# A change to a kernel

A Trainium2 kernel in raw Bass. Each change is traced through the code before it is run; then its result is given, and at the end why.

## The inputs

From the reference program:

~~~python
D_MODEL = 1024
BATCH = 1
SEQ = 256
DEPTH = 1
DEC_BATCH = 1
DEC_SEQ = 64
PAST_LEN = 256
CHUNK = 64
A_HEADS = 8
A_HEAD_DIM = 64
A_WIDTH = A_HEADS * A_HEAD_DIM
A_PAST_CHUNKS = 8
A_BAND = (A_PAST_CHUNKS + 1) * CHUNK
A_MAX_REL = 256
MLP_CHUNK = 128
MLP_GROUPS = 8
MLP_WIDTH = 512
MLP_GROUP_DIM = MLP_WIDTH // MLP_GROUPS
N_IN = 3 * A_WIDTH + 2 * MLP_WIDTH + 2 * D_MODEL
SPLIT_POINTS = (A_WIDTH, 2 * A_WIDTH, 3 * A_WIDTH, 3 * A_WIDTH + MLP_WIDTH,
                3 * A_WIDTH + 2 * MLP_WIDTH, 3 * A_WIDTH + 2 * MLP_WIDTH + D_MODEL)
N_EXPERTS = 64
TOP_K = 8
N_GROUPS = 8
TOPK_GROUPS = 4
EXPERT_DIM = 256
SHARED_DIM = 256
ROUTED_SCALE = 2.5
MOE_BLOCK = 256
PLE_DIM = 256
ALPHA = (2 * DEPTH) ** 0.25
BETA = (8 * DEPTH) ** -0.25
LN_EPS = 1e-5
kernel_name = 'streaming_hybrid_chunkattn_gmlp_moe_step'
~~~

The reference program's inputs, by name, type and shape:

~~~text
x_prompt: float32 [1, 256, 1024]
x_sample: float32 [1, 64, 1024]
cache_attn_k: float32 [1, 1, 256, 8, 64]
cache_attn_v: float32 [1, 1, 256, 8, 64]
p_prompt: float32 [1, 1, 256, 256]
p_sample: float32 [1, 1, 64, 256]
ln_in_g: float32 [1024]
ln_in_b: float32 [1024]
w_in: float32 [1, 1024, 4608]
attn_rel_bias: float32 [1, 8, 513]
mlp_ln_g: float32 [1, 512]
mlp_ln_b: float32 [1, 512]
mlp_w_s: float32 [1, 8, 128, 128]
mlp_b_s: float32 [1, 8, 128]
w_branch_a: float32 [1, 512, 1024]
w_branch_b: float32 [1, 512, 1024]
w_out: float32 [1, 1024, 1024]
ln1_g: float32 [1, 1024]
ln1_b: float32 [1, 1024]
router_w: float32 [1, 1024, 64]
router_bias: float32 [1, 64]
exp_w1: float32 [1, 64, 1024, 256]
exp_w3: float32 [1, 64, 1024, 256]
exp_w2: float32 [1, 64, 256, 1024]
shared_w1: float32 [1, 1024, 256]
shared_w3: float32 [1, 1024, 256]
shared_w2: float32 [1, 256, 1024]
ln2_g: float32 [1, 1024]
ln2_b: float32 [1, 1024]
ple_w_gate: float32 [1, 1024, 1024]
ple_w_proj: float32 [1, 256, 1024]
~~~

## The kernel

This version passes the check below. Parts that the changes do not touch are left out, as marked.

~~~python
from contextlib import ExitStack
import concourse.bass as bass
from concourse import mybir
F32 = mybir.dt.float32
F32R = mybir.dt.float32r
BF16 = mybir.dt.bfloat16
I32 = mybir.dt.int32
ALU = mybir.AluOpType
ACT = mybir.ActivationFunctionType
AX = mybir.AxisListType
ds = bass.ds
P = 128
ROWS = (128, 128, 64)
PAIRED = (128, 128, 128)
TOK = sum(ROWS)
# ... lines 16 to 21 left out
def trunk_step(nc, x_prompt, x_sample, cache_k, cache_v, p_prompt, p_sample, ln_in_g, ln_in_b, w_in,
# ... lines 23 to 26 left out
    D = x_prompt.shape[2]
    KD = D // P
# ... lines 29 to 32 left out
    NE = router_w.shape[2]
# ... lines 34 to 42 left out
    PEXP = 2 * KD * HID + 2 * D
# ... lines 44 to 51 left out
    with ExitStack() as ctx:
        def sb(name, shape, dt=F32):
            return ctx.enter_context(nc.sbuf_tensor(name, shape, dt))
        def sem(name):
            return ctx.enter_context(nc.semaphore(name))
        ring = sb("expert_ring", [P, 2 * 2 * PEXP])
        z = sb("z", [P, ZT * TOK])
        xs = sb("xs", [P, 3, D])
        parts = sb("parts", [P, 2 * 3 * D], F32R)
        xT = parts[:, 0:2 * KD * TOK].rearrange("p (h k t) -> p h k t", h=2, k=KD)
# ... lines 62 to 69 left out
        ident = sb("ident", [P, P])
# ... lines 71 to 73 left out
        stats = sb("stats", [P, 3, 2, 6])
        meanvar = sb("meanvar", [P, 3, 2])
        vareps = sb("vareps", [P, 3])
        std = sb("std", [P, 3])
        rstd = sb("rstd", [P, 3])
# ... lines 79 to 82 left out
        shift = sb("shift", [P, 3])
        lnincol = sb("lnincol", [P, 2, KD])
# ... lines 85 to 90 left out
        PS = ctx.enter_context(nc.psum_tensor("PS", [P, 8, 512], F32))
        def early(at, *shape, rows=P):
# ... lines 93 to 95 left out
            v = ring[0:rows, at:at + n]
# ... lines 97 to 117 left out
        lninrow = early(22016, P, rows=2 * KD)
# ... lines 119 to 123 left out
        yT = xs[:, :, :].rearrange("p t d -> p (t d)")[:, 0:KD * TOK].rearrange("p (k t) -> p k t", k=KD)
        outrows = PS[:, 0:6, :].rearrange("p (t b) s -> p t (b s)", t=3)
        def zv(at, n):
            return z[:, at:at + n]
        lnvec = zv(5376, 2 * D).rearrange("p (a d) -> p a d", a=2)
        hsT = zv(3584, 2 * TOK).rearrange("p (a t) -> p a t", a=2)
        rw = zv(640, KD * NE).rearrange("p (k e) -> p k e", k=KD)
        rbias = zv(1152, NE)
        rtemp = [zv(1280 + 192 * i, 192).rearrange("p (a e) -> p a e", a=3) for i in range(8)]
        score, sel, msel, replaced, maskf, wt, wres, gmax = rtemp
        rsmall = zv(1280 + 8 * 192, 192).rearrange("p (a e) -> p a e", a=3)
# ... lines 135 to 141 stand in the diff
        accT = zv(4224, KD * TOK).rearrange("p (k t) -> p k t", k=KD)
        mean_w = zv(6784, P)
        ln2row = z[0:2 * KD, 6912:6912 + P]
        keep = ZT * TOK - 1600
        pos = zv(keep, 3 * (NE + 8)).rearrange("p (a e) -> p a e", a=3)
        attrs = zv(keep + 216, 3 * (NE + 4) * 5 // 2).bitcast(BF16).rearrange("p (a e f) -> p a e f", a=3, f=5)
        pick_bf = zv(keep + 1178, 3 * 4 * SLOTS // 2).bitcast(BF16).rearrange("p (t s) -> p t s", t=3)
        slots = zv(keep + 726, 4).rearrange("p (j f) -> p j f", j=2)
        iota_slot = zv(keep + 730, SLOTS)
        iota_tok = zv(keep + 794, TP)
        wr1 = wr[:, 1, :, :].rearrange("p k c -> p (k c)")
        sharedT = [wr1[:, TOK * k:TOK * (k + 1)] for k in range(6)] + [zv(3136, TOK), zv(7040, TOK)]
# ... lines 154 to 162 left out
        pleT = xs[:, :, :].rearrange("p t d -> p (t d)")[:, 0:KD * TOK].rearrange("p (k t) -> p k t", k=KD)
        GT = TOK + 2
# ... lines 165 to 167 left out
        squares = ring[:, 3 * PEXP + KD * GT:3 * PEXP + KD * (GT + TOK)].rearrange("p (a t) -> p a t", a=KD)
# ... lines 169 to 175 left out
        RW = PAD + REL
        rel_dram = nc.dram_tensor("rel_rows", (HEADS, RW), F32, kind="Internal")
        x_loaded = [sem(f"x_loaded{t}") for t in range(3)]
        lnin_loaded = sem("lnin_loaded")
# ... lines 180 to 185 stand in the diff
        mlpvec_loaded = sem("mlpvec_loaded")
        bs_loaded = sem("bs_loaded")
        rel_loaded = sem("rel_loaded")
        rel_padded = sem("rel_padded")
# ... lines 190 to 209 left out
        ln_done = sem("ln_done")
        xT_ps = sem("xT_ps")
        xT_ready = sem("xT_ready")
# ... lines 213 to 217 left out
        xT_high = sem("xT_high")
# ... lines 219 to 286 left out
        scat_ps = sem("scat_ps")
        acc_added = sem("acc_added")
        acc_last = sem("acc_last")
# ... lines 290 to 297 stand in the diff
        var_ps = sem("var_ps")
        std2_ready = sem("std2_ready")
        offset_high = sem("offset_high")
        x2_high = sem("x2_high")
        x2_low = sem("x2_low")
# ... lines 303 to 306 left out
        gate_used = sem("gate_used")
# ... lines 308 to 312 left out
        MEAN_BANK, VAR_BANK = 5, 6
# ... lines 314 to 318 left out
        BRANCH_ORDER = (0, 2, 1, 3, 4, 6, 5, 7)
# ... lines 320 to 324 left out
        WL = 32
# ... lines 326 to 331 left out
        def _(sp):
            for t in range(2):
                sp.dma_start(xs[:, t, :], x_prompt[0, P * t:P * (t + 1), :]).then_inc(x_loaded[t], 16)
            sp.dma_start(xs[0:ROWS[2], 2, :], x_sample[0]).then_inc(x_loaded[2], 16)
# ... lines 336 to 445 left out
        def _(pool):
            pool.memset(ident[:, :], 0.0).then_inc(const_zero, 1)
# ... lines 448 to 452 left out
            pool.affine_select(out=ident[:, :], in_=ident[:, :], compare_op=ALU.not_equal, fill=1.0, base=0,
                               pattern=[[-1, P]], channel_multiplier=1)
            pool.affine_select(out=tri[:, :], in_=tri[:, :], compare_op=ALU.is_gt, fill=0.0, base=0,
# ... lines 456 to 458 left out
            def low_half(raw, part, signal):
                part = part.rearrange("p h (k n) -> p h k n", k=4)
                pool.tensor_tensor(part[:, 1, :, :], raw, part[:, 0, :, :].bitcast(F32), ALU.subtract).then_inc(signal, 1)
# ... lines 462 to 472 left out
            for par in range(2):
                pool.wait_ge(w_low, 12 * par + 8)
                toeplitz(prob1[:, 4 * par:4 * par + 4, :], P, par, 256, PAD + 256 - P)
                pool.wait_ge(w_low, 12 * par + 12)
# ... lines 477 to 483 stand in the diff
            pool.wait_ge(ws_loaded, 16)
            pool.affine_select(out=ws, in_=ws, compare_op=ALU.is_ge, fill=0.0, base=0,
                               pattern=[[0, 8], [-1, P]], channel_multiplier=1).then_inc(wsmask_ready, 1)
# ... lines 487 to 490 left out
            pool.dma_start(new_v_prompt[0, 0].rearrange("(a p) h d -> p a (h d)", p=P), v_tok[:, 0:2, :]).then_inc(kv_stored, 16)
            pool.dma_start(new_v_sample[0, 0].rearrange("p h d -> p (h d)"), v_tok[0:ROWS[2], 2, :]).then_inc(kv_stored, 16)
            pool.wait_ge(weight_ready, 1)
# ... lines 494 to 500 stand in the diff
            pool.iota(iota_slot, pattern=[[1, SLOTS]], base=0, channel_multiplier=0, allow_small_or_imprecise_dtypes=True)
            pool.iota(iota_tok, pattern=[[1, TP]], base=0, channel_multiplier=0, allow_small_or_imprecise_dtypes=True)
            for t in range(3):
# ... lines 504 to 507 left out
            pool.tensor_tensor(rparts[:, 1, :, :], rw, rparts[:, 0, :, :].bitcast(F32), ALU.subtract).then_inc(router_low, 1)
# ... lines 509 to 514 left out
            pool.tensor_tensor(xrows[:, 1, 0, :, :], xs[:, 0, :].rearrange("p (c k) -> p k c", k=KD),
                               xrows[:, 0, 0, :, :].bitcast(F32), ALU.subtract).then_inc(xrows_ready, 1)
            pool.memset(mean_w, 1.0 / D)
            pool.wait_ge(acc_scaled, 3)
            pool.wait_ge(shared_copied, KD)
            pool.wait_ge(pick_bf_ready, 3)
            pool.tensor_tensor(accT[:, 0:6, :], accT[:, 0:6, :], wr1[:, 0:6 * TOK].rearrange("p (k t) -> p k t", k=6), ALU.add)\
# ... lines 522 to 533 stand in the diff
                    low_half(gate_w[half][:, :, P * tile:P * (tile + 1)], split[:, 2 * (tile % 2) + half, :, :], gate_low)
        @block.scalar
        def _(act):
            for i, v in enumerate((ln_in_g, ln_in_b)):
                act.dma_start(lninrow[KD * i:KD * (i + 1), :], v.rearrange("(k p) -> k p", k=KD)).then_inc(lnin_loaded, 16)
# ... lines 539 to 544 left out
            def high(tile, half, load, reused, place=None):
                place = (tile if place is None else place) % 4
                act.wait_ge(w_loaded[place // 2], load)
                if reused:
                    act.wait_ge(half_used, 2 * (tile - 2) + half + 1)
                c = place // 2
                raw = wr[:, c, 4 * half:4 * half + 4, P * (place % 2):P * (place % 2) + P]
# ... lines 552 to 578 stand in the diff
                src = PS[:, b:b + 2, :].rearrange("p b (k s) -> p (b k) s", k=4)[:, :, 0:ROWS[t]]
                nc.scalar.activation(xT[:, 0, :, cols(t)], src, ACT.Copy).then_inc(ready, 1)
            with act.Fori(0, FIRST_STEPS) as i:
                for b in range(4):
                    tile = 4 * i + b
                    for half in range(2):
                        high(tile + 2, half, WL * (i + 1) + WL * (b // 2), True, b + 2)
# ... lines 586 to 591 left out
            def high_next(tile):
                for half in range(2):
                    high(tile + 2, half, WL * ((tile + 2) // 4 + 1), True)
# ... lines 595 to 605 left out
            for i in range(1, 4 * (CHUNK_STEPS - FIRST_STEPS)):
# ... lines 607 to 611 left out
                if 2 <= i < 13:
# ... lines 613 to 617 left out
                    for h in {10: (0, 1), 11: (2, 3, 4), 12: (5, 6, 7)}.get(i, (2 * ((i - 2) % 4), 2 * ((i - 2) % 4) + 1)):
                        last = nc.scalar.activation(pr[:, h, :], pr[:, h, :], ACT.Exp, bias=snegmax[0:n, t, h:h + 1],
# ... lines 620 to 629 left out
            def attention_high(j):
                act.wait_ge(oa_ps, j + 1)
                nc.scalar.activation(xT[:, 0, JW + j, :], PS[:, 7 if j % 2 == 0 else 3, 0:TOK], ACT.Copy).then_inc(oa_high, 1)
# ... lines 633 to 637 left out
            nc.scalar.activation(xT[:, 0, 0:JW, :], obT, ACT.Copy).then_inc(ob_high, 1)
# ... lines 639 to 645 left out
            def high_m(i):
                act.wait_ge(half_used, 2 * BRANCH_T + (KD if i < 4 else 2 * KD))
                act.wait_ge(branch_free, 4 + i + 1)
                nc.scalar.activation(xT[:, 0, BRANCH_ORDER[i], :], mT[:, BRANCH_ORDER[i], :], ACT.Copy).then_inc(m_high, 1)
            for u in range(KD):
                for half in range(2):
                    high(BRANCH_T + u + 2, half, WL * ((BRANCH_T + u + 2) // 4 + 1), True)
# ... lines 653 to 657 left out
            for tile in range(OUT_T + 2, OUT_T + KD):
                for half in range(2):
                    high(tile, half, WL * (tile // 4 + 1), True)
# ... lines 661 to 674 left out
            for tile in range(SHARED_T, SHARED_T + 2):
                for half in range(2):
                    high(tile, half, WL * (tile // 4 + 1), True)
# ... lines 678 to 681 left out
            for t in range(3):
                act.wait_ge(x1T_ready, t + 1)
                src = PS[:, 2 * t:2 * t + 2, :].rearrange("p b (k s) -> p (b k) s", k=4)[:, :, 0:ROWS[t]]
                nc.scalar.activation(accT[:, :, cols(t)], src, ACT.Copy, scale=ALPHA).then_inc(acc_scaled, 1)
            act.wait_ge(logits_ps, 1)
            nc.scalar.activation(scoreT[0:NE, :], PS[0:NE, 6, 0:TOK], ACT.Sigmoid).then_inc(score_sig, 1)
            for tile in range(SHARED_T + 2, SHARED_T + 4):
                for half in range(2):
                    high(tile, half, WL * (tile // 4 + 1), True)
# ... lines 691 to 696 left out
            for t in range(3):
                x = xs[0:ROWS[t], t, :].rearrange("p (c k) -> p k c", k=KD)
# ... lines 699 to 714 left out
            def expert_step(n, last=False):
# ... lines 716 to 726 left out
                def high(j, half):
                    act.wait_ge(y_ps, 4 * n + 2 * j + half + 1)
                    nc.scalar.activation(ysplit[:, j, 0, 512 * half:512 * half + 512], PS[:, 5 + half, :], ACT.Copy)\
                        .then_inc(y_high, 1)
# ... lines 731 to 742 left out
                high(0, 0)
                high(0, 1)
                high(1, 0)
                high(1, 1)
# ... lines 747 to 751 left out
            def high_gate(tile, half, used=0):
                if used:
                    act.wait_ge(gate_used, used)
# ... lines 755 to 765 left out
            for k in range(KD):
                act.wait_ge(centred_x2, k + 1)
                nc.scalar.activation(gateT[:, 0, k, 0:TOK], accT[:, k, :], ACT.Identity, scale=ln2col[:, 0, k:k + 1]).then_inc(x2_high, 1)
                nc.scalar.activation(squares[:, k, :], accT[:, k, :], ACT.Square).then_inc(squared, 1)
# ... lines 770 to 772 left out
            nc.scalar.activation(stdT, PS[:, VAR_BANK, 0:TOK], ACT.Sqrt, bias=epscol[:, 0:1]).then_inc(std2_ready, 1)
# ... lines 774 to 779 left out
            for tile in range(KD):
# ... lines 781 to 784 left out
                nc.scalar.activation(sgT[:, tile, 0:TOK], sgT[:, tile, 0:TOK], ACT.Sigmoid, bias=sgT[:, tile, TOK:TOK + 1]).then_inc(gate_sig, 1)
# ... lines 786 to 792 left out
        def _(dve):
            steps = {dve_step: 0, dve_last_step: 0}
            own = [dve_step]
            def step(ins):
                ins.then_inc(own[0], 1)
                steps[own[0]] += 1
                return steps[own[0]]
            def after(n):
                dve.wait_ge(own[0], n)
            def norm_statistics(x, width, rows_ready=None):
                halves = width // 512
                for t in range(3):
                    if rows_ready:
                        dve.wait_ge(rows_ready, t + 1)
                    for h in range(halves):
                        ins = nc.vector.bn_stats(stats[0:ROWS[t], t, h, :], x[0:ROWS[t], t, 512 * h:512 * h + 512])
                    done = step(ins)
                after(done)
                for t in range(3):
                    done = step(nc.vector.bn_aggr(meanvar[0:ROWS[t], t, :], stats[0:ROWS[t], t, 0:halves, :].rearrange("p a b -> p (a b)")))
                after(done)
                nc.vector.tensor_scalar(vareps[:, :], meanvar[:, :, 1], EPS, None, ALU.add).then_inc(var_ready, 1)
            def centre(x, vec, t, src=None):
                src = x if src is None else src
                return step(nc.vector.scalar_tensor_tensor(
                    out=x[0:ROWS[t], t, :], in0=src[0:ROWS[t], t, :], scalar=meanvar[0:ROWS[t], t, 0:1],
                    in1=vec[0:ROWS[t], 0, :], op0=ALU.subtract, op1=ALU.mult))
            def inverse_std(n):
                dve.wait_ge(std_ready, n)
                return step(nc.vector.reciprocal(rstd[:, :], std[:, :]))
            def scale(x, vec, t):
                nc.vector.scalar_tensor_tensor(
                    out=x[0:ROWS[t], t, :], in0=x[0:ROWS[t], t, :], scalar=rstd[0:ROWS[t], t:t + 1],
                    in1=vec[0:ROWS[t], 1, :], op0=ALU.mult, op1=ALU.add).then_inc(ln_done, 1)
            def norm(x, src, width, vec, loaded, n, rows_ready):
# ... lines 828 to 832 left out
                after(inverse)
                scale(x, vec, 0)
                last = centre(x, vec, 2, src)
                after(centred)
                scale(x, vec, 1)
                after(last)
                scale(x, vec, 2)
            def low(tile, half, place=None):
# ... lines 841 to 845 left out
                nc.vector.tensor_tensor(parts[:, 1, :, :], raw, parts[:, 0, :, :].bitcast(F32), ALU.subtract).then_inc(w_low, 1)
            def low_xT(high_sem, ready, bank):
                for t in range(3):
                    dve.wait_ge(high_sem, t + 1)
                    b = bank(t)
                    src = PS[:, b:b + 2, :].rearrange("p b (k s) -> p (b k) s", k=4)[:, :, 0:ROWS[t]]
# ... lines 852 to 894 stand in the diff
            for c in range(2):
                dve.wait_ge(prep_ps, c + 1)
                nc.vector.tensor_copy(ckT[:, :, P * c:P * (c + 1)], PS[:, 6 + c, :].rearrange("p (j s) -> p j s", j=4))\
# ... lines 898 to 907 left out
            after(step(nc.vector.memset(prob0[64:P, :, 64:P], MASKED)))
            def scores(pr, ps, t):
                nc.vector.scalar_tensor_tensor(out=pr, in0=ps, scalar=SCALE, in1=pr, op0=ALU.mult, op1=ALU.add)\
# ... lines 911 to 921 left out
            for w in range(2):
# ... lines 923 to 928 left out
                for par in range(2):
                    nc.vector.scalar_tensor_tensor(
                        out=probs[:, 4 * par + 2 * w:4 * par + 2 * w + 2, :], in0=PS[0:DH, 4 + 2 * par:6 + 2 * par, 0:TOK],
                        scalar=SCALE, in1=probs[:, 4 * par + 2 * w:4 * par + 2 * w + 2, :], op0=ALU.mult, op1=ALU.add)\
                        .then_inc(score_ready, 1)
            group = ((prob1, P), (prob0, P), (probs, DH))
            def maximum(place):
                t = GROUP_ORDER[place]
                pr, n = group[t]
                m = step(nc.vector.tensor_reduce(smax[0:n, t, :], pr, AX.X, ALU.max))
                after(m)
                nc.vector.tensor_scalar(snegmax[0:n, t, :], smax[0:n, t, :], -1.0, None, ALU.mult).then_inc(negmax_ready, 1)
            def divide(place):
# ... lines 942 to 948 left out
                after(step(ins))
                nc.vector.tensor_tensor(pr, pr, srec[0:n, t, :].unsqueeze(2).to_broadcast([n, HEADS, pr.shape[2]]), ALU.mult)\
                    .then_inc(prob_ready, 1)
            dve.wait_ge(score_ready, 6)
            for i in range(1, 4 * (CHUNK_STEPS - FIRST_STEPS)):
# ... lines 954 to 964 left out
                if i >= 13:
                    dve.wait_ge(mlpvec_loaded, 32)
                    centred = centre(vn, mlpvec, i - 13)
                    if i == 13:
                        after(inverse_std(4))
                    after(centred)
                    scale(vn, mlpvec, i - 13)
# ... lines 972 to 979 left out
            def attention_out(j):
                dve.wait_ge(oa_high, j + 1)
                nc.vector.tensor_tensor(xT[:, 1, JW + j, :], PS[:, 7 if j % 2 == 0 else 3, 0:TOK], xT[:, 0, JW + j, :].bitcast(F32),
                                        ALU.subtract).then_inc(oa_ready, 1)
# ... lines 984 to 986 left out
            nc.vector.tensor_tensor(mixed[:, :, 0:2 * P].rearrange("p g (t s) -> p g t s", t=2),
                                    PS[:, 0:4, 0:2 * P].rearrange("p g (t s) -> p g t s", t=2),
                                    bs_rows.unsqueeze(2).to_broadcast([P, 4, 2, P]), ALU.add)
            nc.vector.tensor_tensor(mixed[:, :, 2 * P:TOK], PS[:, 0:4, 2 * P:TOK], bs_rows[:, :, 0:64], ALU.add).then_inc(mix_taken, 1)
            dve.wait_ge(gelu_u, 1)
            dve.wait_ge(mix_taken, 1)
            nc.vector.tensor_tensor(obT, mixed, obT, ALU.mult).then_inc(mix_ready, 1)
# ... lines 994 to 997 left out
            nc.vector.tensor_tensor(xT[:, 1, 0:JW, :], obT, xT[:, 0, 0:JW, :].bitcast(F32), ALU.subtract).then_inc(ob_low, 1)
# ... lines 999 to 1003 left out
            def low_m(i):
                dve.wait_ge(m_high, i + 1)
                m = BRANCH_ORDER[i]
                nc.vector.tensor_tensor(xT[:, 1, m, :], mT[:, m, :], xT[:, 0, m, :].bitcast(F32), ALU.subtract).then_inc(m_low, 1)
            for u in range(KD):
# ... lines 1009 to 1017 left out
                for half in range(2):
                    tile, bank = BRANCH_ORDER[2 * (u % 4) + half], 2 * (u % 4) + half
                    ga, gb = zt[:, GATE_A[tile], :], zt[:, GB0 + tile, :]
                    dve.wait_ge(half_used, 2 * (BRANCH_T + u) + half + 1)
                    if u < 4:
                        nc.vector.tensor_tensor(gb, PS[:, bank, 0:TOK], gb, ALU.mult).then_inc(first_taken, 1)
                    else:
                        after(step(nc.vector.tensor_tensor(ga, PS[:, bank, 0:TOK], ga, ALU.mult)))
                        nc.vector.tensor_tensor(mT[:, tile, :], ga, gb, ALU.add).then_inc(branch_free, 1)
# ... lines 1027 to 1029 left out
            for o in range(KD):
# ... lines 1031 to 1034 left out
                nc.vector.scalar_tensor_tensor(out=woT[:, o, :], in0=yT[:, o, :], scalar=ALPHA, in1=PS[:, o % 4, 0:TOK],
                                               op0=ALU.mult, op1=ALU.add).then_inc(out_free, 1)
            norm(xs, outrows, D, lnvec, (route_loaded, 64), 5, out_ps)
# ... lines 1038 to 1041 left out
            def stage(f):
                done = [step(f(t, ROWS[t])) for t in range(3)]
                after(done[-1])
# ... lines 1045 to 1047 left out
            stage(lambda t, n: nc.vector.tensor_tensor(sel[0:n, t, :], PS[0:n, 7, NE * t:NE * (t + 1)], rbias[0:n, :], ALU.add))
            stage(lambda t, n: nc.vector.tensor_copy(score[0:n, t, :], PS[0:n, 7, NE * t:NE * (t + 1)]))
            for t in range(3):
# ... lines 1051 to 1053 left out
                m = step(last)
            after(m)
            stage(lambda t, n: nc.vector.tensor_tensor(rsmall[0:n, t, 0:8], gmax[0:n, t, 0:64:8], gmax[0:n, t, 1:64:8], ALU.add))
# ... lines 1057 to 1060 left out
            stage(lambda t, n: nc.vector.tensor_scalar(rsmall[0:n, t, 48:56], rsmall[0:n, t, 32:40], 1.5 * MASKED, MASKED,
                                                       ALU.is_ge, ALU.mult))
            stage(lambda t, n: nc.vector.tensor_tensor(
                msel[0:n, t, :].rearrange("p (g i) -> p g i", g=GROUPS), sel[0:n, t, :].rearrange("p (g i) -> p g i", g=GROUPS),
                rsmall[0:n, t, 48:56].unsqueeze(2).to_broadcast([n, GROUPS, PER_GROUP]), ALU.add))
# ... lines 1066 to 1071 left out
            stage(lambda t, n: nc.vector.tensor_tensor(wt[0:n, t, :], maskf[0:n, t, :], score[0:n, t, :], ALU.mult))
            stage(lambda t, n: nc.vector.tensor_reduce(rsmall[0:n, t, 60:61], wt[0:n, t, :], AX.X, ALU.add))
            stage(lambda t, n: nc.vector.reciprocal(rsmall[0:n, t, 61:62], rsmall[0:n, t, 60:61]))
            stage(lambda t, n: nc.vector.tensor_scalar(wt[0:n, t, :], wt[0:n, t, :], rsmall[0:n, t, 61:62], ROUTED_SCALE,
                                                       ALU.mult, ALU.mult))
            def shared_hidden(m):
                dve.wait_ge(shared_silu, m + 1)
                dve.wait_ge(half_used, 2 * SHARED_T + 2 * m + 6)
                nc.vector.tensor_tensor(hsT[:, m, :], hsT[:, m, :], PS[:, 2 + m, 0:TOK], ALU.mult).then_inc(shared_hid, 1)
            shared_hidden(0)
            dve.wait_ge(pos_ps, 1)
            stage(lambda t, n: nc.vector.scalar_tensor_tensor(out=wres[0:n, t, :], in0=PS[0:n, 7, NE * t:NE * (t + 1)], scalar=1.0,
                                                              in1=maskf[0:n, t, :], op0=ALU.add, op1=ALU.mult))
            stage(lambda t, n: nc.vector.tensor_scalar(pos[0:n, t, 0:NE], wres[0:n, t, :], -1.0, None, ALU.add))
            stage(lambda t, n: nc.vector.tensor_scalar(pos[0:n, t, NE:NE + 8], wres[0:n, t, 0:8], -1.0 - SLOTS, None, ALU.add))
            after(step(nc.vector.tensor_copy(pos[64:P, 2, :], pos[0:64, 2, :])))
            shared_hidden(1)
            after(step(nc.vector.tensor_reduce(rounds_f[:, 0:1], PS[0:1, 7, 3 * NE:4 * NE], AX.X, ALU.max)))
            dve.wait_ge(const_ready, 2)
            after(step(nc.vector.tensor_scalar(round_gt[:, :], round_thr[:, :], rounds_f[:, 0:1], None, ALU.is_lt)))
            after(step(nc.vector.tensor_reduce(rounds_f[:, 1:2], round_gt[:, :], AX.X, ALU.add)))
# ... lines 1093 to 1100 left out
            def slot_values():
                for e in range(2):
                    h = slice(64 * e, 64 * e + 64)
                    ps = PS[h, 4, 0:20].rearrange("p (j f) -> p j f", j=2)
                    nc.vector.tensor_reduce(slots[h, :, 0], ps[:, :, 5 * e:5 * e + 3], AX.X, ALU.add).then_inc(slots_ready, 1)
                    nc.vector.tensor_reduce(slots[h, :, 1], ps[:, :, 5 * e + 3:5 * e + 5], AX.X, ALU.add).then_inc(slots_ready, 1)
            picks(0, pick, pick_ready, PAIRED)
            for t in range(1, 3):
                dve.wait_ge(xrows_high, t + 1)
                x = xs[0:ROWS[t], t, :].rearrange("p (c k) -> p k c", k=KD)
                low = xrows[0:P, 1, 1, :, :] if t == 1 else xrows[64:P, 0, 2, :, :]
                nc.vector.tensor_tensor(low, x, xrows[0:ROWS[t], 0, t, :, :].bitcast(F32), ALU.subtract).then_inc(xrows_ready, 1)
            for i in range(3):
                for at, k in ((0, NE), (NE, 4)):
                    for t in range(3):
                        done = step(nc.vector.tensor_copy(attrs[0:ROWS[t], t, at:at + k, i], wt[0:ROWS[t], t, 0:k]))
                after(done)
                if i < 2:
                    stage(lambda t, n: nc.vector.tensor_tensor(wt[0:n, t, :], wt[0:n, t, :], attrs[0:n, t, 0:NE, i], ALU.subtract))
# ... lines 1120 to 1126 left out
            def expert_step(n, expert, last=False):
# ... lines 1128 to 1132 left out
                for j in range(2):
                    dve.wait_ge(silu_done, 2 * n + j + 1)
                    nc.vector.scalar_tensor_tensor(out=hid[:, j, :], in0=PS[:, 2 + j, HID:2 * HID],
                                                   scalar=slots[:, j, 0:1], in1=act_h[:, j, :],
                                                   op0=ALU.mult, op1=ALU.mult).then_inc(hid_ready, 1)
                for j in range(2):
# ... lines 1139 to 1142 left out
                    for half in range(2):
                        dve.wait_ge(y_high, 4 * n + 2 * j + half + 1)
                        c = slice(512 * half, 512 * half + 512)
                        nc.vector.tensor_tensor(ysplit[:, j, 1, c], PS[:, 5 + half, :], ysplit[:, j, 0, c].bitcast(F32),
                                                ALU.subtract).then_inc(y_low, 1)
                for q in range(KD):
                    dve.wait_ge(scat_ps, KD * n + q + 1)
                    nc.vector.tensor_tensor(accT[:, q, :], accT[:, q, :], PS[:, SCAT_BANK[q], 0:TOK], ALU.add)\
                        .then_inc(acc_last if last else acc_added, 1)
# ... lines 1152 to 1157 left out
            with dve.If(more > 0):
                with dve.Fori(0, more) as r:
                    dve.wait_ge(pick_ready, r * (3 * STEPS) + 3 * STEPS + 3)
                    dve.wait_ge(pick_bf_ready, r * (3 * STEPS) + 3 * STEPS + 3)
                    for t in range(3):
                        moved = nc.vector.tensor_scalar(pos[:, t, :], pos[:, t, :], -float(SLOTS), None, ALU.add)
# ... lines 1164 to 1170 left out
            def low_gate(tile, half):
                parts = split[:, 2 * (tile % 2) + half, :, :].rearrange("p h (k n) -> p h k n", k=4)
                dve.wait_ge(gate_high, GATE_ORDER.index((tile, half)) + 1)
                nc.vector.tensor_tensor(parts[:, 1, :, :], gate_w[half][:, :, P * tile:P * (tile + 1)],
                                        parts[:, 0, :, :].bitcast(F32), ALU.subtract).then_inc(gate_low, 1)
# ... lines 1176 to 1179 left out
            nc.vector.tensor_tensor(gateT[:, 1, :, TOK:GT], ln2col[:, 1, :].unsqueeze(2).to_broadcast([P, KD, 2]),
                                    gateT[:, 0, :, TOK:GT].bitcast(F32), ALU.subtract)
            dve.wait_ge(mean_ps, 1)
            nc.vector.memset(rstdT[:, TOK:GT], 1.0)
            def low_x2(k):
                dve.wait_ge(x2_high, k + 1)
                nc.vector.scalar_tensor_tensor(out=gateT[:, 1, k, 0:TOK], in0=accT[:, k, :], scalar=ln2col[:, 0, k:k + 1],
                                               in1=gateT[:, 0, k, 0:TOK].bitcast(F32), op0=ALU.mult, op1=ALU.subtract).then_inc(x2_low, 1)
            for k in range(KD):
                nc.vector.tensor_tensor(accT[:, k, :], accT[:, k, :], PS[:, MEAN_BANK, 0:TOK], ALU.subtract).then_inc(centred_x2, 1)
# ... lines 1190 to 1193 left out
            after(step(nc.vector.reciprocal(rstdT[:, 0:TOK], stdT)))
            def scale_gate(tile):
                dve.wait_ge(gate_used, 2 * tile + 2)
                nc.vector.tensor_tensor(sgT[:, tile, :], PS[:, GATE_BANK[tile], 0:GT], rstdT, ALU.mult).then_inc(gate_scaled, 1)
            def scale_x2(k):
                return step(nc.vector.scalar_tensor_tensor(out=accT[:, k, :], in0=accT[:, k, :], scalar=ln2col[:, 0, k:k + 1], in1=rstdT[:, 0:TOK],
                                                           op0=ALU.mult, op1=ALU.mult))
# ... lines 1201 to 1206 left out
            dve.wait_ge(squared, KD)
            for tile in range(KD):
                scale_gate(tile)
                scaled = scale_x2(tile)
                dve.wait_ge(gate_sig, tile + 1)
                after(step(nc.vector.tensor_tensor(sgT[:, tile, 0:TOK], sgT[:, tile, 0:TOK], pleT[:, tile, :], ALU.mult)))
                after(scaled)
                nc.vector.scalar_tensor_tensor(out=sgT[:, tile, 0:TOK], in0=accT[:, tile, :], scalar=ln2col[:, 1, tile:tile + 1],
                                               in1=sgT[:, tile, 0:TOK], op0=ALU.add, op1=ALU.add).then_inc(yT_ready, 1)
# ... lines 1216 to 1218 left out
        def _(pe):
            def transpose_rows(src, t, bank, signal):
                for k in range(KD):
                    ins = pe.transpose(PS[:, bank + k // 4, P * (k % 4):P * (k % 4) + ROWS[t]],
                                       src[0:ROWS[t], t, P * k:P * (k + 1)], ident[0:ROWS[t], 0:ROWS[t]])
# ... lines 1224 to 1243 stand in the diff
                w = split[:, 2 * tile + k // 4, :, P * (k % 4):P * (k % 4 + 1)]
                for wp, xp in ((0, 0), (0, 1), (1, 0)):
                    ins = pe.matmul(PS[:, tile, 0:TOK], w[:, wp, :], xT[:, xp, k, :], start=(k == 0 and (wp, xp) == (0, 0)),
                                    stop=(k == KD - 1 and wp == 1))
                return ins
            for s in range(KD + 2):
                if s < KD:
                    pe.wait_ge(xT_ready, s + 1)
# ... lines 1252 to 1258 left out
            for c in range(2):
                for j in range(JW):
                    ins = pe.transpose(PS[:, 6 + c, P * j:P * (j + 1)], ck[:, c, P * j:P * (j + 1)], ident[:, :])
                ins.then_inc(prep_ps, 1)
            pe.sem_inc(proj_free, 4)
            def products(out, s, k0, start, stop, ready=None):
                for k in range(4):
# ... lines 1266 to 1268 left out
                    for wp, xp in ((0, 0), (0, 1), (1, 0)):
                        ins = pe.matmul(out, w[:, wp, :], xT[:, xp, k0 + k, :], start=(start and k == 0 and (wp, xp) == (0, 0)),
# ... lines 1271 to 1279 left out
            def tile_in(tile, bank):
                for half in range(2):
                    pe.wait_ge(w_low, 2 * tile + half + 1)
                    products(PS[:, bank, 0:TOK], 2 * (tile % 2) + half, 4 * half, half == 0, half == 1).then_inc(half_used, 1)
            def rows_of(first, t, bank):
                for j in range(JW):
                    ins = pe.transpose(PS[0:ROWS[t], bank, P * j:P * (j + 1)], zt[:, first + j, cols(t)], ident[:, :])
# ... lines 1287 to 1319 left out
            for g in range(8):
                ins = pe.transpose(PS[:, 2 + g // 4, P * (g % 4):P * (g % 4 + 1)], ws[:, g, :], ident[:, :])
# ... lines 1322 to 1339 left out
            def turn_probs(j):
                b = 4 if j % 2 == 0 else 0
                for e in range(2):
                    h = 4 * e + j
                    pe.transpose(PS[:, b + e, 0:P], prob0[:, h, :], ident[:, :])
                    for c in range(2):
                        pe.transpose(PS[:, b + e, P * (c + 1):P * (c + 2)], prob1[:, h, P * c:P * (c + 1)], ident[:, :])
                for e in range(2):
                    for c in range(2):
                        pe.transpose(PS[:, b + 2, 192 * e + 64 * c:192 * e + 64 * c + 64], probs[:, 4 * e + j, P * c:P * (c + 1)],
                                     ident[0:DH, 0:DH])
                for e in range(2):
                    ins = pe.transpose(PS[0:DH, b + 2, 192 * e + 128:192 * e + 192], probs[:, 4 * e + j, 256:TOK], ident[0:DH, 0:DH])
                ins.then_inc(probT_ps, 1)
            def attend(j):
# ... lines 1355 to 1357 left out
                bank = 7 if j % 2 == 0 else 3
                if j >= 2:
                    pe.wait_ge(oa_ready, j - 1)
                for product in range(6):
                    for e in range(2):
                        rows, c, o = slice(64 * e, 64 * e + 64), slice(64 * (2 * j + e), 64 * (2 * j + e) + 64), 192 * e
                        pt, ps = probT[:, j, e, :], probT[:, j, 2, :]
                        if product == 0:
                            pe.matmul(PS[rows, bank, 0:P], v_tok[:, 0, c], pt[:, backwards(0, P)], start=True, stop=True)
                        if product == 1:
                            pe.matmul(PS[rows, bank, P:2 * P], v_tok[:, 0, c], pt[:, backwards(P, 2 * P)], start=True, stop=False)
                        if product == 2:
                            pe.matmul(PS[rows, bank, P:2 * P], v_tok[:, 1, c], pt[:, backwards(2 * P, 3 * P)], start=False, stop=True)
                        if product == 3:
                            pe.matmul(PS[rows, bank, 256:TOK], cv[:, 0, c], ps[:, backwards(o, o + 64)], start=True, stop=False)
                        if product == 4:
                            pe.matmul(PS[rows, bank, 256:TOK], cv[:, 1, c], ps[:, backwards(o + 64, o + 128)], start=False, stop=False)
                        if product == 5:
                            ins = pe.matmul(PS[rows, bank, 256:TOK], v_tok[0:DH, 2, c], ps[0:DH, backwards(o + 128, o + 192)], start=False, stop=True)
# ... lines 1377 to 1383 stand in the diff
                for g in range(8):
                    par = slice(64 * (g % 2), 64 * (g % 2) + 64)
                    ins = pe.matmul(PS[par, g // 2, cols(t)], vn[0:n, t, 64 * g:64 * g + 64], wsT[0:n, g, 0:n],
# ... lines 1387 to 1420 left out
            for t in range(3):
                for m in range(2):
                    ins = pe.transpose(PS[:, 6 + m, cols(t)], p_tok[0:ROWS[t], t, P * m:P * (m + 1)], ident[0:ROWS[t], 0:ROWS[t]])
            ins.then_inc(pT_ps, 1)
            pe.wait_ge(out_free, 4 + KD)
            for t in range(3):
                for j in range(KD):
                    ins = pe.transpose(PS[0:ROWS[t], 2 * t + j // 4, P * (j % 4):P * (j % 4 + 1)], woT[:, j, cols(t)], ident[:, :])
# ... lines 1429 to 1434 left out
                                    start=(m == 0), stop=(m == 1))
                ins.then_inc(ple_ps, 1)
            pe.wait_ge(pT_ready, 1)
# ... lines 1438 to 1444 stand in the diff
            pe.wait_ge(ple_ready, KD)
            fill(6, 6)
            pe.wait_ge(router_low, 1)
            pe.wait_ge(x1T_ready, 3)
            for k in range(KD):
                for wp, xp in ((0, 0), (0, 1), (1, 0)):
                    at = (wp * KD + k) * NE
                    ins = pe.matmul(PS[:, 6, 0:TOK], marks[:, at:at + P], xT[:, xp, k, :], start=(k == 0 and (wp, xp) == (0, 0)),
# ... lines 1453 to 1461 left out
            for t in range(3):
                ins = pe.transpose(PS[0:ROWS[t], 7, NE * t:NE * (t + 1)], scoreT[0:NE, cols(t)], ident[0:NE, 0:NE])
# ... lines 1464 to 1468 left out
            pe.transpose(PS[:, 6, 384:384 + 2 * KD], ln2row, ident[0:2 * KD, 0:2 * KD]).then_inc(ln2_ps, 1)
# ... lines 1470 to 1498 left out
            def expert_step(n, expert, first=False, last=False):
# ... lines 1500 to 1509 left out
                def turn_hidden(pairs_of=(0, 1)):
                    pe.wait_ge(hid_ready, 2 * n + pairs_of[-1] + 1)
                    for j in pairs_of:
                        for k in range(2):
                            ins = pe.transpose(PS[:, 4, HID * j + P * k:HID * j + P * (k + 1)], hid[:, j, k::2], ident[:, :])
# ... lines 1515 to 1525 left out
                def scatter(q, j):
                    if j == 0 and q >= AHEAD:
                        pe.wait_ge(*((acc_last, q - AHEAD + 2) if last else (acc_added, KD * n + q - AHEAD + 3)))
# ... lines 1529 to 1601 left out
                    pe.wait_ge(y_low, 4 * n + 3 + q // 4)
                    scatter(q, 1)
            expert_step(0, 4, first=True)
            more = further[0]
# ... lines 1606 to 1625 stand in the diff
                if g == 2:
                    for t in range(3):
                        pe.wait_ge(y_ready[t], 1)
                for t in range(3):
                    for j in range(k0, k1):
                        ins = pe.transpose(PS[0:ROWS[t], 2 + 3 * (g % 2) + t, P * (j - k0):P * (j - k0 + 1)], sgT[:, j, cols(t)],
                                           ident[:, :])
# ... lines 1633 to 1650 stand in the diff
                    if k % 4 == 0:
                        pe.wait_ge(gate_low, GATE_ORDER.index((tile, k // 4)) + 1)
                    gate_chunk(tile, k)
                for g in range(2):
# ... lines 1655 to 1682 left out
~~~

## The check

Each version is built for the chip and then run in the instruction-level simulator with its race detector on. The run must end, and the outputs must be finite and agree with the reference within bounds. A version can fail by a data race, a semaphore race, a deadlock, NaN or inf, wrong values, a read of memory that it has not written, or a refusal by the build. The simulator fills memory that was never written with NaN and refuses most reads of bytes that still belong to an earlier tile.

## Change 1, to the kernel above

~~~diff
--- before.py
+++ after.py
@@ -135,7 +135,6 @@
         scoreT = zv(3136, TOK)
         mask = zv(1280 + 9 * 192, 96).bitcast(BF16).rearrange("p (a e) -> p a e", a=3)
         xgT = zv(0, KD * 4 * SLOTS).rearrange("p (k s) -> p k s", k=KD)
-        pairs = zv(0, 7 * TOK).rearrange("p (a t) -> p a t", t=TOK)
         act_h = zv(2048, 2 * HID).rearrange("p (a d) -> p a d", a=2)
         hid = zv(2560, 2 * HID).rearrange("p (a d) -> p a d", a=2)
         hidT = zv(3072, 2 * HID).rearrange("p (a k s) -> p a k s", a=2, k=2)
@@ -180,6 +179,9 @@
         lnin_ps = sem("lnin_ps")
         lnin_turned = sem("lnin_turned")
         shift_ready = sem("shift_ready")
+        rows_done = sem("rows_done")
+        bank_free = sem("bank_free")
+        last_rows_done = sem("last_rows_done")
         w_loaded = [sem(f"w_loaded{c}") for c in range(2)]
         cache_loaded = sem("cache_loaded")
         ws_loaded = sem("ws_loaded")
@@ -290,8 +292,6 @@
         ple_ps = sem("ple_ps")
         ple_ready = sem("ple_ready")
         ple_moved = sem("ple_moved")
-        acc_paired = sem("acc_paired")
-        squares_paired = sem("squares_paired")
         mean_ps = sem("mean_ps")
         centred_x2 = sem("centred_x2")
         squared = sem("squared")
@@ -477,7 +477,7 @@
                 toeplitz(prob0[:, 4 * par:4 * par + 4, :], P, par, P, PAD + 256)
                 pool.wait_ge(w_low, 12 * par + 16)
                 toeplitz(probs[:, 4 * par:4 * par + 4, :], DH, par, TOK, PAD)
-            pool.wait_ge(ln_done, 3)
+            pool.wait_ge(lnin_turned, 1)
             pool.wait_ge(proj_free, 4 + 4)
             for t in range(3):
                 pool.tensor_copy(qback[:, :, cols(t)], zt[:, Q0:Q0 + 4, backwards(P * t, P * t + ROWS[t])]).then_inc(q_turned, 1)
@@ -494,7 +494,7 @@
             pool.tensor_tensor(probs, probs, srec[0:DH, 2, :].unsqueeze(2).to_broadcast([DH, HEADS, TOK]), ALU.mult).then_inc(prob_ready, 1)
             pool.wait_ge(weight_ready, 2)
             pool.tensor_tensor(prob0, prob0, srec[:, 1, :].unsqueeze(2).to_broadcast([P, HEADS, P]), ALU.mult).then_inc(prob_ready, 1)
-            pool.wait_ge(ln_done, 6)
+            pool.wait_ge(ln_done, 3)
             pool.dma_start(new_mlp_prompt[0, 0], vn[:, 1, :]).then_inc(kv_stored, 16)
             pool.dma_start(new_mlp_sample[0, 0], vn[0:ROWS[2], 2, :]).then_inc(kv_stored, 16)
             pool.wait_ge(branch_free, 4 + KD)
@@ -522,12 +522,6 @@
                 .then_inc(shared_added, 1)
             for k in (6, 7):
                 pool.tensor_tensor(accT[:, k, :], accT[:, k, :], sharedT[k], ALU.add).then_inc(shared_added, 1)
-            for i in range(3):
-                pool.wait_ge(acc_last, 2 * i + 2)
-                pool.tensor_tensor(pairs[:, i, :], accT[:, 2 * i, :], accT[:, 2 * i + 1, :], ALU.add).then_inc(acc_paired, 1)
-            for i in range(4):
-                pool.wait_ge(squared, 2 * i + 2)
-                pool.tensor_tensor(pairs[:, 3 + i, :], squares[:, 2 * i, :], squares[:, 2 * i + 1, :], ALU.add).then_inc(squares_paired, 1)
             for tile in range(2, KD):
                 for half in range(2):
                     pool.wait_ge(gate_high, GATE_ORDER.index((tile, half)) + 1)
@@ -552,27 +546,28 @@
                 nc.scalar.activation(split[:, 2 * (place % 2) + half, 0, :].rearrange("p (k n) -> p k n", k=4), raw, ACT.Copy)\
                     .then_inc(w_high, 1)
             nc.scalar.preload_act_table(ACT.Sqrt)
-            for t in range(3):
+            def row_std(t):
                 n = ROWS[t]
                 act.wait_ge(var_ready, t + 1)
                 nc.scalar.activation(std[0:n, t:t + 1], vareps[0:n, t:t + 1], ACT.Sqrt).then_inc(std_ready, 1)
+            for t in range(2):
+                row_std(t)
                 act.wait_ge(shift_ready, t + 1)
-                nc.scalar.activation(xs[0:n, t, :], xs[0:n, t, :], ACT.Identity, bias=shift[0:n, t:t + 1], scale=rstd[0:n, t:t + 1])\
-                    .then_inc(ln_done, 1)
+                nc.scalar.activation(xs[:, t, :], xs[:, t, :], ACT.Identity, bias=shift[:, t:t + 1], scale=rstd[:, t:t + 1])\
+                    .then_inc(rows_done, 1)
             def high_x(k):
                 nc.scalar.activation(xT[:, 0, k, :], PS[:, k, 0:TOK], ACT.Identity, bias=lnincol[:, 1, k:k + 1], scale=lnincol[:, 0, k:k + 1])\
                     .then_inc(xT_high, 1)
             high(0, 0, WL, False)
+            row_std(2)
             high(1, 0, WL, False)
+            high(0, 1, WL, False)
+            high(1, 1, WL, False)
             act.wait_ge(lnin_turned, 1)
             act.wait_ge(xT_ps, 3)
-            high_x(0)
-            high_x(1)
-            high(0, 1, WL, False)
-            high_x(2)
-            high_x(3)
-            high(1, 1, WL, False)
-            for k in range(4, KD):
+            for k in range(KD):
+                if k == KD - 1:
+                    act.wait_ge(bank_free, 1)
                 high_x(k)
             def high_tile(ps_sem, ready, b, t):
                 act.wait_ge(ps_sem, t + 1)
@@ -852,43 +847,34 @@
                     nc.vector.tensor_tensor(xT[:, 1, :, cols(t)], src, xT[:, 0, :, cols(t)].bitcast(F32), ALU.subtract)\
                         .then_inc(ready, 1)
             after(step(nc.vector.memset(meanvar[:, :, :], 1.0)))
-            dve.wait_ge(lnin_ps, 1)
-            nc.vector.tensor_copy(lnincol[:, :, :].rearrange("p i k -> p (i k)"), PS[:, 7, 384:384 + 2 * KD]).then_inc(lnin_turned, 1)
-            def row_statistics(t):
+            def row_variance(t):
                 n = ROWS[t]
                 dve.wait_ge(x_loaded[t], 16)
                 for h in range(2):
-                    done = step(nc.vector.bn_stats(stats[0:n, t, h, :], xs[0:n, t, 512 * h:512 * h + 512]))
-                return done
-            def row_variance(t, counted):
-                n = ROWS[t]
+                    counted = step(nc.vector.bn_stats(stats[0:n, t, h, :], xs[0:n, t, 512 * h:512 * h + 512]))
                 after(counted)
                 after(step(nc.vector.bn_aggr(meanvar[0:n, t, :], stats[0:n, t, :, :].rearrange("p a b -> p (a b)"))))
                 nc.vector.tensor_scalar(vareps[0:n, t:t + 1], meanvar[0:n, t, 1:2], EPS, None, ALU.add).then_inc(var_ready, 1)
-            def row_shift(t):
+            def row_inverse(t):
                 n = ROWS[t]
                 dve.wait_ge(std_ready, t + 1)
                 after(step(nc.vector.reciprocal(rstd[0:n, t:t + 1], std[0:n, t:t + 1])))
-                nc.vector.scalar_tensor_tensor(out=shift[0:n, t:t + 1], in0=meanvar[0:n, t, 0:1], scalar=-1.0, in1=rstd[0:n, t:t + 1],
+            for t in range(2):
+                row_variance(t)
+                row_inverse(t)
+                nc.vector.scalar_tensor_tensor(out=shift[:, t:t + 1], in0=meanvar[:, t, 0:1], scalar=-1.0, in1=rstd[:, t:t + 1],
                                                op0=ALU.mult, op1=ALU.mult).then_inc(shift_ready, 1)
-            row_variance(0, row_statistics(0))
-            counted = row_statistics(1)
-            row_shift(0)
-            row_variance(1, counted)
-            counted = row_statistics(2)
-            row_shift(1)
-            row_variance(2, counted)
-            row_shift(2)
-            for k in range(KD + 1):
-                made = scaled if k else None
-                if k < KD:
-                    dve.wait_ge(xT_high, k + 1)
-                    scaled = step(nc.vector.tensor_scalar(yT[:, k, :], PS[:, k, 0:TOK], lnincol[:, 0, k:k + 1], lnincol[:, 1, k:k + 1],
-                                                          ALU.mult, ALU.add))
-                if k:
-                    after(made)
-                    nc.vector.tensor_tensor(xT[:, 1, k - 1, :], yT[:, k - 1, :], xT[:, 0, k - 1, :].bitcast(F32), ALU.subtract)\
-                        .then_inc(xT_ready, 1)
+            row_variance(2)
+            dve.wait_ge(lnin_ps, 1)
+            nc.vector.tensor_copy(lnincol[:, :, :].rearrange("p i k -> p (i k)"), PS[:, 7, 384:384 + 2 * KD]).then_inc(lnin_turned, 1)
+            row_inverse(2)
+            nc.vector.tensor_scalar(xs[0:ROWS[2], 2, :], xs[0:ROWS[2], 2, :], meanvar[0:ROWS[2], 2, 0:1], rstd[0:ROWS[2], 2:3],
+                                    ALU.subtract, ALU.mult).then_inc(last_rows_done, 1)
+            for k in range(KD):
+                dve.wait_ge(xT_high, k + 1)
+                after(step(nc.vector.tensor_scalar(yT[:, k, :], PS[:, k, 0:TOK], lnincol[:, 0, k:k + 1], lnincol[:, 1, k:k + 1],
+                                                   ALU.mult, ALU.add)))
+                nc.vector.tensor_tensor(xT[:, 1, k, :], yT[:, k, :], xT[:, 0, k, :].bitcast(F32), ALU.subtract).then_inc(xT_ready, 1)
             dve.wait_ge(w_low, 4)
             for half in range(2):
                 low(2, half)
@@ -1224,20 +1210,24 @@
                 ins.then_inc(signal, 1)
             def fill(n, bank, at=0):
                 for i in range(n):
-                    pe.matmul(PS[:, bank, at:at + P], ident[:, :], ident[:, :], start=True, stop=True)
+                    ins = pe.matmul(PS[:, bank, at:at + P], ident[:, :], ident[:, :], start=True, stop=True)
+                return ins
             pe.wait_ge(const_ready, 1)
-            pe.wait_ge(lnin_loaded, 32)
-            pe.transpose(PS[:, 7, 384:384 + 2 * KD], lninrow, ident[0:2 * KD, 0:2 * KD]).then_inc(lnin_ps, 1)
             pe.wait_ge(var_ready, 1)
-            fill(8, 6, 384)
-            pe.wait_ge(lnin_turned, 1)
-            for t in range(3):
-                pe.wait_ge(ln_done, t + 1)
+            fill(9, 6, 384)
+            for t in range(3):
+                if t == 2:
+                    pe.wait_ge(lnin_loaded, 32)
+                    pe.transpose(PS[:, 7, 384:384 + 2 * KD], lninrow, ident[0:2 * KD, 0:2 * KD]).then_inc(lnin_ps, 1)
+                    pe.wait_ge(last_rows_done, 1)
+                else:
+                    pe.wait_ge(rows_done, t + 1)
                 for k in range(KD):
                     ins = pe.transpose(PS[:, k, cols(t)], xs[0:ROWS[t], t, P * k:P * (k + 1)], ident[0:ROWS[t], 0:ROWS[t]])
                 ins.then_inc(xT_ps, 1)
                 if t < 2:
-                    fill(3, 6, 384)
+                    fill((2, 6)[t], 6, 384)
+            fill(14, 7, 384).then_inc(bank_free, 1)
             def chunk_products(tile, k):
                 if k % 4 == 0:
                     pe.wait_ge(w_low, FIRST_HALVES.index((tile, k // 4)) + 1)
@@ -1377,7 +1367,7 @@
                 ins.then_inc(oa_ps, 1)
             pe.wait_ge(prob_ready, 3)
             turn_probs(0)
-            pe.wait_ge(ln_done, 6)
+            pe.wait_ge(ln_done, 3)
             pe.wait_ge(proj_free, 4 + 4 * CHUNK_STEPS)
             for t in range(3):
                 n = ROWS[t]
@@ -1438,7 +1428,7 @@
             for k in range(6):
                 embed(k)
             for t in range(3):
-                pe.wait_ge(ln_done, 7 + t)
+                pe.wait_ge(ln_done, 4 + t)
                 transpose_rows(xs, t, 2 * t, x1T_ps)
                 if t < 2:
                     embed(6 + t)
@@ -1606,20 +1596,17 @@
             with pe.Fori(1, more * STEPS + STEPS - 1) as i:
                 expert_step(i, ((i + 1) % STEPS) * 4)
             expert_step(more * STEPS + STEPS - 1, None, last=True)
-            for i in range(3):
-                pe.wait_ge(acc_paired, i + 1)
-                pe.matmul(PS[:, MEAN_BANK, 0:TOK], mean_w, pairs[:, i, :], start=(i == 0), stop=False)
-            for k in (6, 7):
+            for k in range(KD):
                 pe.wait_ge(acc_last, k + 1)
-                ins = pe.matmul(PS[:, MEAN_BANK, 0:TOK], mean_w, accT[:, k, :], start=False, stop=(k == KD - 1))
+                ins = pe.matmul(PS[:, MEAN_BANK, 0:TOK], mean_w, accT[:, k, :], start=(k == 0), stop=(k == KD - 1))
             ins.then_inc(mean_ps, 1)
             def gate_chunk(tile, k):
                 w = split[:, 2 * (tile % 2) + k // 4, :, P * (k % 4):P * (k % 4 + 1)]
                 for wp, xp in ((0, 0), (0, 1), (1, 0)):
                     ins = pe.matmul(PS[:, GATE_BANK[tile], 0:GT], w[:, wp, :], gateT[:, xp, k, :], start=(k == 0 and (wp, xp) == (0, 0)),
                                     stop=(k == KD - 1 and wp == 1))
-                if k % 4 == 3 and (tile, k) != (1, 3):
-                    ins.then_inc(gate_used, 2 if tile == 1 else 1)
+                if k % 4 == 3:
+                    ins.then_inc(gate_used, 1)
             def gate_turn(g):
                 k0, k1 = GATE_GROUPS[g]
                 pe.wait_ge(yT_ready, k1)
@@ -1633,18 +1620,13 @@
                     ins.then_inc(gate_rows, 1)
             pe.wait_ge(gate_low, 4)
             fill(8, 7)
-            for s in range(KD + 2):
-                if s < KD:
-                    pe.wait_ge(x2_low, s + 1)
-                    gate_chunk(0, s)
-                if s >= 2:
-                    gate_chunk(1, s - 2)
-                if s % 2 and s >= 3:
-                    i = (s - 3) // 2
-                    pe.wait_ge(squares_paired, i + 1)
-                    ins = pe.matmul(PS[:, VAR_BANK, 0:TOK], mean_w, pairs[:, 3 + i, :], start=(i == 0), stop=(i == 3))
+            for k in range(KD):
+                pe.wait_ge(x2_low, k + 1)
+                gate_chunk(0, k)
+                pe.wait_ge(squared, k + 1)
+                ins = pe.matmul(PS[:, VAR_BANK, 0:TOK], mean_w, squares[:, k, :], start=(k == 0), stop=(k == KD - 1))
             ins.then_inc(var_ps, 1)
-            for tile in range(2, KD):
+            for tile in range(1, KD):
                 if tile > 2:
                     pe.wait_ge(gate_scaled, tile - 2)
                 for k in range(KD):
~~~

### Trace

1. The hunks in order:
   - `pairs` (z 0..7*TOK) is removed.
   - `rows_done`, `bank_free` and `last_rows_done` are added. `acc_paired` and `squares_paired` are removed.
   - Pool waits `lnin_turned` 1 instead of `ln_done` 3, and `ln_done` 3 instead of 6.
   - Pool's two pair-sum loops are removed.
   - ACT: `row_std` is split out, rows 0 and 1 are normalised on ACT, all four `high` calls come before `high_x`, and `bank_free` is awaited before k=7.
   - DVE: the statistics are reordered, the `lnincol` copy moves after `row_variance(2)`, row group 2 is normalised by `tensor_scalar`, and the yT loop is no longer pipelined.
   - PE: `fill` returns an instruction, the `lnin` transpose moves to t=2, fill counts change, and 14 fills go to bank 7 columns 384..511.
   - PE `ln_done` waits change from 6 to 3 and from 7+t to 4+t.
   - PE tail: the mean comes from eight accT chunks. `gate_used` rises by 1 per half. The variance comes from eight squares. Tile 1 moves into the later loop.

2. Startup, possible cycle among ACT, DVE and PE.
   - DVE does `row_variance(0)` (var_ready 1), waits std_ready 1, computes rstd, then shift_ready 1. ACT does `row_std(0)`, waits shift_ready 1, and gives rows_done 1. The same happens for t=1.
   - DVE then runs `row_variance(2)` (var_ready 3) and waits `lnin_ps`.
   - PE gets rows_done 1 and 2, then waits `lnin_loaded` 32 (two DMAs of 16, at the head of the ACT stream) and gives lnin_ps.
   - ACT reaches `row_std(2)` after `high(0, 0, ...)`, which needs only `w_loaded`. std_ready becomes 3.
   - DVE copies `lnincol`, inverts, and gives last_rows_done 1. PE transposes group 2, so xT_ps is 3.
   - ACT waits lnin_turned 1 and xT_ps 3. Neither depends on later ACT work, so no cycle forms.

3. Are the new DVE operands and their predecessors sound?
   - `tensor_scalar(xs[0:64, 2, :], ..., meanvar[0:64, 2, 0:1], rstd[0:64, 2:3], subtract, mult)` has one SBUF stream and two fp32 pointer scalars, all starting at partition 0.
   - The Trainium skill's scalar-operand page asks that both scalars share a dtype, and they do. The skill's VectorE page also warns that a value just written on DVE can be read stale as a scalar.
   - `after(step(reciprocal))` stands between the two instructions. meanvar was awaited through `after(step(bn_aggr))`. (x - mean) * rstd is the same value as before.
   - For t=0,1, shift is computed after the awaited reciprocal, and ACT reads rstd and shift after shift_ready. Both row groups have 128 rows, so `[:, t]` covers them.

4. Bank 7.
   - The `lnin` transpose writes columns 384..399 and DVE reads them. Could PE's k=7 transpose write bank 7 during that read? PE first waits `last_rows_done`, raised by a later DVE instruction. The Trainium skill gives DVE as a strict FIFO, and waits on `std_ready` and `after` lie between. That closes it.
   - The 14 fills write columns 384..511 of bank 7 with start=True. Group 2's data is at 256..319, and TOK is 320. A start clears only bits, not data, so xT's source stays.
   - Could ACT read bank 7 during the fills? `if k == KD - 1: act.wait_ge(bank_free, 1)` precedes the k=7 read, and the increment is on the last fill, where matmuls complete in order. DVE's k=7 read of bank 7 comes only after xT_high 8.
   - ACT's reads of banks 0..6 start after xT_ps 3, when the bank 6 fills have already completed. Closed.

5. The yT loop.
   - yT overlays `xs`. Its first write follows xT_high 1, hence xT_ps 3, hence all reads of xs.
   - k=0: yT chunk 0 is written and awaited, xT low is written, and xT_ready becomes 1. k=4 and k=7 run alike, ending at 8.
   - PE's first projection writes bank 0 after xT_ready 1, when ACT (xT_high 1) and DVE (`after`) have both finished bank 0. Tile 1 on bank 1 begins no earlier than its input chunk 0. The exact line is left out, but the surrounding `range(KD + 2)` loop is not changed.
   - DVE reads `lnincol` after its own copy, ordered through lnin_turned and xT_high.

6. Weight halves. The `high` order stays (0,0), (1,0), (0,1), (1,1), so w_high counts keep their meaning for the low halves.

7. The ln_done numbers.
   - The input norm no longer raises it. The mlp `scale` calls give 1..3 and the x1 norm 4..6.
   - Printed waits are 3 on Pool, 3 on PE and 4+t on PE, which match.
   - Pool's earlier wait for input rows becomes lnin_turned 1, followed by `proj_free` 8, which is reached only after xT_ready 8. That is strictly later than all input rows, so nothing is lost.
   - std_ready still reaches 3 before `inverse_std(4)`. A further ln_done wait in left-out lines cannot be checked.

8. Mean matmuls.
   - The old first matmul needed acc_last 2 and the new one needs acc_last 1. Could bank 5 still hold a scatter result? `SCAT_BANK` is left out.
   - In the last step, `scatter(7, 0)` waits acc_last 7-AHEAD+2. For any AHEAD up to 7 that is already at least 2, so PE's knowledge on entry is not weaker than before.
   - The y reads of bank 5 are closed by the y_low wait before the last scatters.
   - Who orders `mean_w`? acc_paired came from Pool. Now acc_last comes from DVE. Pool writes mean_w before its accT additions that raise `shared_added`, and DVE's accT additions must follow those. The DVE wait itself is in a left-out line, but the same bytes of accT require it.
   - DVE changes accT only after mean_ps, which is on the k=7 matmul.

9. gate_used and the tail loop.
   - Old: 1, 2, then 4 after (1,7). New: 1, 2, 3, 4. `scale_gate` waits 2*tile+2, that is 2, 4, and so on, which holds. A reuse wait of 3 for slot 2 now means (1, half 0) is read, which is exactly what it needs. 4 is also reached.
   - k=0: x2_low 1, `gate_chunk(0, 0)`, squared 1, start=True. k=7 has stop, then var_ps.
   - ACT raises x2_high and squared on centred_x2 alone in the printed loop. If it waits for gate_used afterwards, PE supplies 1 and 2 in the loop and 3 and 4 without needing ACT's Sqrt. No cycle.
   - Tile 1 waits gate_low at most 4, already met by `pe.wait_ge(gate_low, 4)`. Its bank was used alongside banks 5 and 6 before, and it now starts later.

10. Pool's removed waits. Could `low_half` now run too early, or could Pool's gate_low increments mix with DVE's? Each waits gate_high of its own half. That ACT write needs the slot released by gate_used, which exists only after PE saw gate_low 4. So both questions close. Squares are read by PE before var_ps, and accT is rescaled after `squared` KD. No printed line names `pairs` any longer.

11. Weighing. No fault follows from the printed lines. The riskiest new access is the bank 7 fill beside the ACT and DVE reads, closed by the `bank_free` wait. Next is the `mean_w` read, ordered through shared_added and acc_last. What remains is a stale ln_done wait or a bank table in left-out lines. The forecast is a pass.

Verdict before the run: it passes the check (chance of passing: 88 in 100).

### Result

The version passed the check. It also gave the right result on a Trainium2 chip.

## Why change 1 passed

A near version failed with a data race:

~~~text
PsumBankConflict: PSUM bank conflict (core 0): Activation READ(PS) and the earlier PE WRITE(PS) both use PSUM bank 6, partitions 0-31, and nothing orders them: the earlier instruction is PE instruction #51 and engine Activation is only synchronized with PE instructions through #42.
Prior Instruction I-2272 :  PE Matmult out=[dt.float32@PS_set+3456:[[4096, 128], [1, 128]]] in=[dt.float32@ident_set:[[128, 128], [1, 128]], dt.float32@ident_set:[[128, 128], [1, 128]]] start_tensor_calc=True stop_tensor_calc=True tile_size=(128, 128) tile_position=(0, 0) 
[cut]
~~~

From that version to this one:

~~~diff
--- before.py
+++ after.py
@@ -181,4 +181,5 @@
         shift_ready = sem("shift_ready")
         rows_done = sem("rows_done")
+        bank_free = sem("bank_free")
         last_rows_done = sem("last_rows_done")
         w_loaded = [sem(f"w_loaded{c}") for c in range(2)]
@@ -566,4 +567,6 @@
             act.wait_ge(xT_ps, 3)
             for k in range(KD):
+                if k == KD - 1:
+                    act.wait_ge(bank_free, 1)
                 high_x(k)
             def high_tile(ps_sem, ready, b, t):
@@ -1208,5 +1211,6 @@
             def fill(n, bank, at=0):
                 for i in range(n):
-                    pe.matmul(PS[:, bank, at:at + P], ident[:, :], ident[:, :], start=True, stop=True)
+                    ins = pe.matmul(PS[:, bank, at:at + P], ident[:, :], ident[:, :], start=True, stop=True)
+                return ins
             pe.wait_ge(const_ready, 1)
             pe.wait_ge(var_ready, 1)
@@ -1222,5 +1226,7 @@
                     ins = pe.transpose(PS[:, k, cols(t)], xs[0:ROWS[t], t, P * k:P * (k + 1)], ident[0:ROWS[t], 0:ROWS[t]])
                 ins.then_inc(xT_ps, 1)
-                fill((2, 6, 14)[t], 6, 384)
+                if t < 2:
+                    fill((2, 6)[t], 6, 384)
+            fill(14, 7, 384).then_inc(bank_free, 1)
             def chunk_products(tile, k):
                 if k % 4 == 0:
~~~

The easiest place to break is the group of warming matmuls that PE issues after the third set of input transposes. They come after the `xT_ps` increment, so `act.wait_ge(xT_ps, 3)` does not cover them.

The near version ran `fill((2, 6, 14)[t], 6, 384)`. Its last 14 fills wrote bank 6 while ACT could read `PS[:, 6, 0:TOK]` in `high_x(6)`. The message's out offset 3456 is 6 * 512 + 384. It says Activation is synchronized with PE only through #42, while the writer is #51.

Columns 384..511 and 0..319 do not overlap, but the deciding rule goes by bank and quadrant. The message states it, and the Trainium skill's PSUM page says the same.

In this version `fill(14, 7, 384).then_inc(bank_free, 1)` moves those fills to bank 7, and `act.wait_ge(bank_free, 1)` precedes `high_x(7)`, the only ACT read of that bank here. The increment sits on the last fill, and matmuls complete in program order. DVE's k=7 read of bank 7 follows `xT_high` 8, so it is covered too; its earlier `lnincol` read of bank 7 ends before these fills, since PE first waits for `last_rows_done`. The startup's bank 6 fills that remain (9, 2 and 6) precede the third `xT_ps` increment. In the original kernel no fill followed the third transposes: `if t < 2: fill(3, 6, 384)`.

The trace in hindsight. The forecast was right. Step 4 decided it: it placed the 14 fills in bank 7, found the `bank_free` wait before the k=7 read, and noted that the bank 6 fills end before `xT_ps` 3. Steps 5 (start of tile 1 in the projection), 8 (`SCAT_BANK`, `AHEAD`, the DVE wait on `shared_added`), 9 (`GATE_ORDER`, the last waits of ACT) and 10 (the `used` values of `high_gate`) rested in part on left-out lines. The pass settles for the checker the doubt about a stale `ln_done` wait and those about bank tables; the separate chip run gave the right result.

To carry over. When filler matmuls are added or moved after the increment that releases a PSUM bank's reader, check whether they write that bank, even at disjoint columns, and whether the reader waits on an increment carried by the last filler or by a later matmul, or PE waits for the reader to finish before the fillers.
